# A change to a kernel

A Trainium2 kernel in raw Bass. Each change is traced through the code before it is run; then its result is given, and at the end why.

## The inputs

From the reference program:

~~~python
D_MODEL = 1024
BATCH = 1
SEQ = 256
DEPTH = 1
CHUNK = 64
N_MIXERS = 3
PLE_DIM = 256
D_FF = 4 * D_MODEL
NORM_EPS = 1e-6
SSM_GROUP = 16
SSM_GROUPS = D_MODEL // SSM_GROUP
SSM_STATE = 64
DT_MIN = 1e-3
DT_MAX = 1e-1
CONV_WIDTH = 3
FOX_HEAD_DIM = 64
FOX_HEADS = D_MODEL // FOX_HEAD_DIM
Q_BLOCK = 128
N_SSM_LAYERS = len(range(0, DEPTH, N_MIXERS))
N_CONV_LAYERS = len(range(1, DEPTH, N_MIXERS))
N_FOX_LAYERS = len(range(2, DEPTH, N_MIXERS))
DEPTH_2 = 2
GRID_W = 64
CTX_LEN = 256
HEAD_DIM = 64
BRANCH_WIDTH = D_MODEL // 2
FOURIER_GROUP_DIM = 64
FOURIER_GROUPS = BRANCH_WIDTH // FOURIER_GROUP_DIM
CONV_WIDTH_2 = BRANCH_WIDTH
CONV_KERNEL = 31
GQA_Q_HEADS = BRANCH_WIDTH // HEAD_DIM
GQA_GROUP = 4
GQA_KV_HEADS = GQA_Q_HEADS // GQA_GROUP
DIFF_QK_DIM = HEAD_DIM
DIFF_V_DIM = 2 * HEAD_DIM
DIFF_HEADS = BRANCH_WIDTH // DIFF_V_DIM
N_BRANCH = 4
FFN_HIDDEN = -(-8 * D_MODEL // (3 * 256)) * 256
ROPE_BASE = 10000.0
AXIS_ROT_DIM = HEAD_DIM // 2
EPS = 1e-6
def setup_inputs(seed=0):
    out = dict(first_inputs(seed))
    for name, value in second_inputs(seed + 1).items():
        if name != "x":
            out[name + "_2"] = value
    return out
def setup_inputs(seed=0):
    import zlib
    import numpy as np
    out = dict(_drawn_inputs(seed))
    spreads = {}
    factors = {'norm_ple': 8.0,
     'ssm_lam_re': 8.0,
     'ssm_lam_im': 2.874,
     'ssm_log_dt': 2.889,
     'ssm_b_re': 3.976,
     'ssm_b_im': 3.963,
     'ssm_c_re': 4.088,
     'ssm_c_im': 3.996,
     'norm_mix_2': 8.0,
     'conv_b_2': 8.0,
     'conv_ln_g_2': 8.0,
     'conv_ln_b_2': 8.0,
     'q_norm_2': 8.0,
     'k_norm_2': 8.0,
     'lam_q1_2': 4.267,
     'lam_k1_2': 3.067,
     'lam_q2_2': 3.862,
     'lam_k2_2': 5.504,
     'diff_norm_2': 8.0,
     'norm_ffn_2': 6.947,
     'final_norm_2': 2.908}
    for name, (base, spread) in spreads.items():
        noise = np.random.default_rng([zlib.crc32(name.encode()), seed]).standard_normal(out[name].shape)
        drawn = base * np.exp(spread * noise) if base else spread * noise
        out[name] = __import__('jax').numpy.asarray(drawn.astype(out[name].dtype))
    for name, factor in factors.items():
        out[name] = (out[name] * factor).astype(out[name].dtype)
    return out
~~~

## The kernel

This version passes the check below. Parts that the changes do not touch are left out, as marked.

~~~python
from contextlib import ExitStack, contextmanager
import numpy as np
import concourse.bass as bass
from concourse import mybir
F32 = mybir.dt.float32
F32R = mybir.dt.float32r
I32 = mybir.dt.int32
ALU = mybir.AluOpType
ACT = mybir.ActivationFunctionType
AX_X = mybir.AxisListType.X
P = 128
D = 1024
KD = D // P
# ... lines 14 to 18 left out
GROUPS, GH, STATE = 64, 16, 64
CH = 8
NCH = SEQ // CH
PAIRS = GROUPS // 2
# ... lines 23 to 31 left out
C_ID, C_DFT, C_DIM, C_ROPE, C_EYE, C_END = 0, 128, 1152, 1408, 1536, 1552
RING = 4
# ... lines 34 to 55 left out
class Tally:
    def __init__(self, eng, sem):
        self.eng, self.sem, self.n, self.it, self.per = eng, sem, 0, None, 0
    def add(self, ins):
        ins.then_inc(self.sem, 1)
        self.n += 1
        return ins
    def value(self):
        return self.n if self.it is None else self.it * self.per + self.n
    def wait(self):
        self.eng.wait_ge(self.sem, self.value())
    @contextmanager
    def loop(self, it, trips, per):
        start = self.n
        self.it, self.per = it, per
        yield
        assert self.n - start == per, (self.n - start, per)
        self.it, self.per, self.n = None, 0, start + trips * per
class Phase:
    def __init__(self, name, n, body, src, kts, cols, units=1):
        self.name, self.n, self.body, self.src, self.units = name, n, body, src, units
        self.kts, self.cols = kts, cols
def repeat(eng, trips, body, peel_first=False, peel_last=False):
# ... lines 79 to 88 left out
def build(nc, A, out):
    ctx = ExitStack()
    with ctx:
        base = [nc.sbuf_base]
        def at(name, shape, dt=F32, offset=None):
            off = base[0] if offset is None else offset
            off = (off + 31) // 32 * 32
            t = nc.alloc_sbuf_tensor_at(name, shape, dt, offset=off)
            size = 4
            for s in shape[1:]:
                size *= s
            if offset is None:
                base[0] = off + size
            return t, off, off + size
        def sb(name, shape, dt=F32):
            return at(name, shape, dt)[0]
        def sem(name):
            return ctx.enter_context(nc.semaphore(name))
        const = sb("const", [P, C_END])
        ones = sb("ones", [P, P])
# ... lines 109 to 111 left out
        sc = sb("sc", [P, KD, 2])
# ... lines 113 to 122 left out
        ident = const[:, C_ID:C_ID + P]
        gb = ctx.enter_context(nc.psum_tensor("gb", [P, 4, 512], F32))
        mb = ctx.enter_context(nc.psum_tensor("mb", [P, 4, 512], F32))
        def area(start, limit):
            o = [start]
            def take(name, shape, dt=F32):
                t, _, e = at(name, shape, dt, offset=o[0])
# ... lines 130 to 132 left out
            take.mark = o
# ... lines 134 to 138 left out
        lnat = part_a("lnat", [PAIRS, 4, P])
        sq32 = part_a("sq32", [NCH, D])
        part_b = area(arena0, arena0 + 20992)
        ksb = at("ksb", [GH, 32, P], F32, offset=part_b.mark[0])[0]
        F = part_b("F", [P, 2, 4, 2, CH, GH])
        tF = part_b("tF", [P, 8 * CH * GH])
        w1 = part_b("w1", [P, 4, 2, P])
        tE = part_b("tE", [P, 8 * (CH + 1) * GH])
        part_c = area(arena0 + 20992, arena0 + 32768)
        V = part_c("V", [P, NCH, 2, PAIRS])
        pwr = part_c("pwr", [P, CH, 2, PAIRS])
        tS = part_c("tS", [P, 3, 2, PAIRS])
        sst = part_c("sst", [NCH, 4, CH])
        part_d = area(arena0 + 32768, end)
        h32 = at("h32", [NCH, CH, D], F32, offset=part_d.mark[0])[0]
        E = part_d("E", [P, PAIRS, 2, CH + 1, GH])
        toep_at = part_d.mark[0]
        toep = part_d("toep", [P, GROUPS, P])
        hn = at("hn", [NCH, GROUPS, CH, GH], F32, offset=toep_at)[0]
        U = part_d("U", [P, GROUPS, NCH])
        s_at = part_d.mark[0]
        S = part_d("S", [P, NCH, 2, PAIRS])
        Bn = at("Bn", [P, 2, PAIRS, GH], F32, offset=s_at)[0]
        y_at = part_d.mark[0]
        ysb = part_d("ysb", [NCH, 2, CH, 8, GH])
        gainb = at("gainb", [NCH, D], F32, offset=y_at)[0]
        pw = part_d("pw", [P, CH + 1, 2, PAIRS])
# ... lines 166 to 171 stand in the diff
        part_m = area(arena1, end)
        th = part_m("th", [P, 2, 512])
        pr = part_m("pr", [P, 2, 512])
        diag = part_m("diag", [P, 4, P])
        sqr = part_m("sqr", [P, 4, 512])
        arena2 = part_m.mark[0]
# ... lines 178 to 184 left out
        assert cx_at >= part_p.mark[0]
# ... lines 186 to 189 left out
        cxnat = at("cxnat", [P, 2, D], F32, offset=cx_at)[0]
        PROBS = 6
        probs = at("probs", [P, PROBS, 512], F32, offset=arena1)[0]
        onat = at("onat", [P, 2, D], F32, offset=arena1)[0]
        sqr2 = over_pr("sqr2", [P, 4, 512])
        probt = at("probt", [P, 2, 512], F32, offset=arena1 + 12288)[0]
# ... lines 196 to 201 left out
        hid_at = part_2.mark[0]
        mix = part_2("mix", [P, KD, SEQ + CTX])
        lamv = at("lamv", [P, 4, 2 * 64], F32, offset=hid_at)[0]
        brh = part_2("brh", [P, 4, SEQ + CTX], F32R)
        brl = part_2("brl", [P, 4, SEQ + CTX], F32R)
        z_at = part_2.mark[0]
# ... lines 208 to 210 left out
        after_conv = z1.mark[0]
# ... lines 212 to 215 left out
        z2.mark[0] = after_conv
# ... lines 217 to 225 left out
        fhh = part_h("fhh", [P, FH, SEQ + CTX], F32R)
        fhl = part_h("fhl", [P, FH, SEQ + CTX], F32R)
        s_const = sem("const_loaded")
        s_nat = sem("naturals_loaded")
# ... lines 230 to 236 stand in the diff
        w_ready = sem("weights_lo_ready")
        mm_done = sem("half_block_multiplied")
        drained = [sem(f"unit_drained{i}") for i in range(2)]
        s_act = sem("act_step")
        s_dve = sem("dve_step")
        s_pool = sem("pool_step")
        s_ones = sem("ones_set")
# ... lines 244 to 258 left out
        s_E = sem("E_ready")
        s_ss = sem("squares_summed")
        s_h = sem("h_ready")
        s_U = sem("U_transposed")
# ... lines 263 to 268 stand in the diff
        s_Kd = sem("K_with_skip")
        s_T = sem("toeplitz_placed")
        s_T0 = sem("toeplitz_zeroed")
        s_Y = sem("Y_multiplied")
# ... lines 273 to 356 left out
        ada = [phase(f"ada{l}", 24, 4, lambda it, j, l=l: cols(wada[l], it * 1024 + j * 256), [KD] * 4, 256)
# ... lines 358 to 368 left out
        for l in range(LAYERS):
# ... lines 370 to 394 left out
            for half, (t0, nt, ns) in enumerate(((0, 12, (12,)), (12, 10, (8, 2)))):
# ... lines 396 to 402 left out
                q["f2", half] = phase(
                    f"ffn2_{l}{half}", 8, 4,
                    lambda it, j, t0=t0, nt=nt, f2v=f2v: f2v[:, t0:t0 + nt, bass.ds(it * 512 + j * P, P)],
                    [nt] * 4, P)
            L2.append(q)
        g0 = 0
        for p in phases:
            p.g0 = g0
            g0 += p.n
        ADA = p_glu.g0
        u0 = 0
        for p in phases[2:]:
            p.m0 = p.g0 - ADA
            p.u0 = u0
            u0 += p.n // p.units
        NBLK = g0
        kt_of = {}
        for p in phases:
            for i in range(p.n):
                kt_of[p.g0 + i] = p.kts[i % p.body]
        def rawv(slot, kt, ncol=256):
            return raw[:, slot, 0:kt * ncol].rearrange("p (k n) -> p k n", k=kt)
        def half_shape(p, j):
            return (p.kts[j], P) if p.cols == 256 else (p.kts[j] // 2, p.cols)
        def raw_half(p, j, h):
            kt, n = half_shape(p, j)
            r = rawv((p.g0 + j) % RING, p.kts[j], p.cols)
# ... lines 430 to 435 left out
        def load(sp, p, it):
            for j in range(p.body):
                g = p.g0 + j
                first = g + (it if isinstance(it, int) else 1) * p.body
# ... lines 440 to 446 stand in the diff
            if p.n > p.body:
                assert p.body % RING == 0
                eng.wait_ge(landed[g % RING], it * (p.body // RING * 16) + (g // RING + 1) * 16)
            else:
                eng.wait_ge(landed[g % RING], 16 * (g // RING + 1))
        block = ctx.enter_context(nc.Block())
        @block.sync
        def _(sp):
            sp.dma_start(const[:, :], A["consts"]).then_inc(s_const, 16)
# ... lines 456 to 464 left out
            sp.wait_ge(s_vz, 1)
            nd = 0
            for r, n, k in vec:
                sp.dma_start(vnat[r:r + k, 0, :], rows(n)).then_inc(s_nat, 16)
                nd += 1
            for l in range(LAYERS):
                sp.dma_start(vnat[0:TAPS * 4, 1 + l, :],
# ... lines 472 to 474 left out
            for n, k in vec3:
                sp.dma_start(vnat[r:r + k, 3, :], rows(n)).then_inc(s_nat, 16)
                r += k
                nd += 1
            sp.dma_start(lnat[:, 0, :], A["ssm_lam_re"][0].rearrange("(q g) p -> q (g p)", g=2)).then_inc(s_nat, 16)
            sp.dma_start(lnat[:, 1, :], A["ssm_lam_im"][0].rearrange("(q g) p -> q (g p)", g=2)).then_inc(s_nat, 16)
            sp.dma_start(lnat[:, 3, 0:2], A["ssm_log_dt"][0].rearrange("(q g) -> q g", g=2)).then_inc(s_nat, 16)
            nd += 3
            assert nd == NAT_SP
            for p in phases:
                if p.n // p.body >= 4:
                    repeat(sp, p.n // p.body, lambda it, p=p: load(sp, p, it), peel_first=(p is ada[0]))
                else:
                    for it in range(p.n // p.body):
                        load(sp, p, it)
            sp.wait_ge(s_out, 16 * 2)
# ... lines 491 to 500 left out
        def wait_drained(eng, p, it, j, more=0):
# ... lines 502 to 504 left out
        def it_min(it):
            return it if isinstance(it, int) else 0
# ... lines 507 to 515 left out
        def split_hi(act, g, h):
# ... lines 517 to 521 left out
            nc.scalar.copy(split_half(wh, p, j, h), raw_half(p, j, h)).then_inc(hi_ready, 1)
# ... lines 523 to 532 left out
        def gemm_act(act, p, evac, before=None):
            def turn(it):
                for j in range(p.body):
                    if before is not None:
                        before(it, j)
                    nxt = ahead(p, it, j)
                    if nxt is not None:
                        split_hi(act, nxt, 0)
                    evac(it, j)
                    if nxt is not None:
                        split_hi(act, nxt, 1)
# ... lines 544 to 584 left out
        def rsqrt(T1, ms, y, t, ib, total, scale, eps):
            def step(ins):
                T1.add(ins)
                T1.wait()
# ... lines 589 to 596 left out
        def rms_dve(dve, T1, n, dg, count, eps):
# ... lines 598 to 604 left out
            T1.wait()
            dve.sem_inc(s_dg, 1)
            dve.wait_ge(s_rb, n + 1)
        def squares(T1, ring, f, nf, ts, done=False):
# ... lines 609 to 611 left out
            T1.wait()
            ins = nc.vector.tensor_tensor(dst, xs, xs, ALU.mult)
            if f >= 2:
                T1.add(ins)
                T1.wait()
# ... lines 617 to 623 left out
        def operand_act(act, n, ring, shift=None):
            _, T, _ = NORMS[n]
            for k in range(KD):
                act.wait_ge(s_xn, op0[n] - KD + k + 1)
                if shift is None:
                    nc.scalar.copy(xh[:, k, 0:T], ring[:, k % 4, 0:T]).then_inc(s_xh, 1)
# ... lines 630 to 634 left out
        def norm_dve(dve, T1, n, gain, ring, dg, in_place=False, shift=None):
            _, T, _ = NORMS[n]
            rms_dve(dve, T1, n, dg, D, EPS)
            if in_place:
# ... lines 639 to 641 left out
                T1.wait()
# ... lines 643 to 684 left out
        def attend_pe(pe, l, kind):
            mine = items(l, kind)
            pe.wait_ge(s_qtc, TN[l, kind] + len(tlist(l, kind)))
            def scores(n):
                _, _, t, h, (k0, k1), c0 = ITEMS[n]
                for c in scores_of(n):
# ... lines 691 to 698 left out
                    nc.tensor.matmul(gb[:, c % 4, 0:k1 - k0], lhs, rhs, start=True, stop=True).then_inc(s_sm, 1)
# ... lines 700 to 733 left out
        def attend_act(act, l, kind):
# ... lines 735 to 745 left out
            def copies(n):
# ... lines 747 to 749 left out
                nc.scalar.copy(probt[:, n % 2, 0:nk(n)], mb[:, n % 2, 0:nk(n)]).then_inc(s_tc, 1)
# ... lines 751 to 755 left out
        def attend_dve(dve, D1, l, kind, o):
# ... lines 757 to 765 left out
            def difference(n):
# ... lines 767 to 769 left out
                D1.wait()
                D1.add(v.tensor_scalar(mx[:, 2, (c + 1) % 8:(c + 1) % 8 + 1], mx[:, 2, (c + 1) % 8:(c + 1) % 8 + 1],
                                       lamb[:, l:l + 1], None, ALU.mult))
                D1.wait()
                p0, p1 = probs[:, c % PROBS, 0:nk(n)], probs[:, (c + 1) % PROBS, 0:nk(n)]
                D1.add(v.tensor_scalar(p1, p1, mx[:, 2, (c + 1) % 8:(c + 1) % 8 + 1], None, ALU.mult))
                D1.wait()
                v.scalar_tensor_tensor(p0, p0, mx[:, 2, c % 8:c % 8 + 1], p1, ALU.mult, ALU.add).then_inc(s_wd, 1)
            def outs(n):
                _, _, t, h, _, c = ITEMS[n]
                if kind == "g":
                    D1.add(v.reciprocal(mx[:, 2, c % 8:c % 8 + 1], mx[:, 1, c % 8:c % 8 + 1]))
                    D1.wait()
# ... lines 783 to 920 left out
        def branch4(pe, l, b, before=None):
# ... lines 922 to 972 left out
        def ffn2_pe(pe, p, T):
            def turn(it):
                for j in range(p.body):
                    m, kt = p.m0 + j, p.kts[j]
                    wait_drained(pe, p, it, j)
                    o = unit_view(p, j, T)
                    for k in range(kt):
                        h, kk = divmod(k, kt // 2)
                        if kk == 0:
                            pe.wait_ge(w_ready, it * (2 * p.body) + (2 * m + h + 1))
                            H, L = split_half(wh, p, j, h), split_half(wl, p, j, h)
                        XH, XL = fhh[:, k, 0:T], fhl[:, k, 0:T]
                        nc.tensor.matmul(o, H[:, kk, :], XH, start=(k == 0), stop=False)
                        nc.tensor.matmul(o, H[:, kk, :], XL, start=False, stop=False)
                        ins = nc.tensor.matmul(o, L[:, kk, :], XH, start=False, stop=(k == kt - 1))
                        if kk == kt // 2 - 1:
                            ins.then_inc(mm_done, 1)
            repeat(pe, p.n // p.body, turn)
        def layer_act(act, l):
# ... lines 992 to 997 left out
            for s_ in range(nt // 2):
                i = s_ + 2 * l
                act.wait_ge(s_d1, i + 1)
                nc.scalar.copy(dft1[:, :, :], mb[:, :, :]).then_inc(s_d1c, 1)
# ... lines 1002 to 1004 left out
                for f in range(4):
                    nc.scalar.copy(brh[:, f, s_ * SEQ:(s_ + 1) * SEQ], mb[:, f, 0:SEQ]).then_inc(s_brh, 1)
# ... lines 1007 to 1015 left out
            for f in range(4):
                act.wait_ge(s_cs, 4 * l + f + 1)
                nc.scalar.copy(brh[:, f, 0:T], sqr2[:, f, 0:T]).then_inc(s_brh, 1)
# ... lines 1019 to 1032 left out
            for k in range(KD):
                nc.scalar.copy(xh[:, k, 0:T], mix[:, k, 0:T]).then_inc(s_mh, 1)
# ... lines 1035 to 1043 left out
        def ffn1_act(act, l, half, i, T):
# ... lines 1045 to 1059 left out
            for it in range(trips):
                for j in range(p.body):
                    nxt = ahead(p, it, j)
# ... lines 1063 to 1067 left out
        def back_act(act, l, b):
            T = layer_T(l)
            act.wait_ge(s_ott, 2 * l + b - 1)
            for f in range(4):
# ... lines 1072 to 1074 left out
                else:
                    nc.scalar.copy(brh[:, f, 0:T], src).then_inc(s_brh, 1)
        def layer_dve(dve, D1, l):
# ... lines 1078 to 1081 left out
            def step(ins):
                D1.add(ins)
                D1.wait()
# ... lines 1085 to 1102 left out
            D1.wait()
            def taps(k0, k1):
                for k in range(k0, k1):
                    for f in range(4):
# ... lines 1107 to 1112 left out
                        else:
                            dve.wait_ge(s_dve, D1.n - 3)
# ... lines 1115 to 1140 left out
            D1.wait()
            dve.sem_inc(s_cy, 1)
# ... lines 1143 to 1161 left out
            def head_norm(t_, w, ntk, gain):
# ... lines 1163 to 1169 left out
                D1.wait()
# ... lines 1171 to 1178 left out
                D1.wait()
            def rotate(t_, w):
# ... lines 1181 to 1193 left out
                D1.wait()
            def meanwhile(b, steps, share):
# ... lines 1196 to 1199 left out
                D1.wait()
                dve.sem_inc(s_qn, 1)
# ... lines 1202 to 1211 left out
            dve.sem_inc(s_oh, 1)
# ... lines 1213 to 1219 left out
            dve.sem_inc(s_qv, 1)
# ... lines 1221 to 1228 left out
            D1.wait()
# ... lines 1230 to 1234 left out
            D1.wait()
            dve.sem_inc(s_oh, 1)
            back_dve(dve, l, 3)
            branch_dve(3)
            D1.wait()
            dve.sem_inc(s_mx, 1)
# ... lines 1241 to 1264 left out
            for half in range(2):
                for i in range(1 + half):
                    p, f0 = q["f1", half, i], ffn_pair0(l, half, i)
                    t0 = 4 * 2 * i if half else 0
                    for it in range(p.n // p.body):
                        for j in range(0, p.body, 2):
# ... lines 1271 to 1278 left out
                            dve.sem_inc(drained[unit(p, j + 1)[0]], 1)
                            dve.sem_inc(s_fp, 1)
# ... lines 1281 to 1285 left out
            D1.wait()
            dve.sem_inc(s_res, 1)
# ... lines 1288 to 1300 left out
        def _(act):
# ... lines 1302 to 1309 left out
            act.dma_start(gainb[:, :], A["norm_mix"][0, :].partition_broadcast(NCH)).then_inc(s_bd, 16)
            act.dma_start(Db, A["ssm_d"][0].rearrange("(k g h) -> k g h", k=4, h=GH)
                          .partition_broadcast(GH)).then_inc(s_bd, 16)
# ... lines 1313 to 1316 left out
            nc.scalar.copy(sm[:, 0:3, :], mb[:, 1, 0:96].rearrange("p (a q) -> p a q", a=3)).then_inc(s_params, 1)
            act.wait_ge(s_params, 1)
            A1.add(nc.scalar.activation(sm[:, 3, :], sm[:, 2, :], ACT.Exp))
            A1.wait()
            act.sem_inc(s_dt, 1)
            nc.scalar.copy(vecs[:, :], mb[:, 0, :]).then_inc(s_params, 1)
            nc.scalar.copy(Ct[:, 0, :, :], mb[:, 2, :].rearrange("p (q h) -> p q h", h=GH)).then_inc(s_params, 1)
            nc.scalar.mul(Ct[:, 1, :, :], mb[:, 3, :].rearrange("p (q h) -> p q h", h=GH), -1.0).then_inc(s_params, 1)
            act.wait_ge(s_params, 4)
            A1.add(nc.scalar.activation(sc[:, :, 0:1], vecs[:, V_C:V_C + 8].rearrange("p (k o) -> p k o", o=1),
                                        ACT.Tanh, scale=0.5))
            A1.add(nc.scalar.activation(sc[:, :, 1:2], vecs[:, V_CC:V_CC + 8].rearrange("p (k o) -> p k o", o=1),
# ... lines 1329 to 1333 left out
            A1.wait()
            act.sem_inc(s_sin, 1)
            act.wait_ge(s_h32, 16)
            for j in range(CH):
                if j:
                    A1.wait()
                A1.add(nc.scalar.activation(sq32[:, :], h32[:, j, :], ACT.Square, accum_out=sst[:, 0, j:j + 1]))
            A1.wait()
            act.sem_inc(s_ss, 1)
            act.wait_ge(s_xt, 1)
            nc.scalar.copy(x[:, :, 0:SEQ], gb[:, :, :].rearrange("p b (k t) -> p (b k) t", k=2)).then_inc(s_x1, 1)
            act.wait_ge(s_pw, 1)
            for j in range(CH):
# ... lines 1347 to 1359 stand in the diff
                act.wait_ge(s_w1t, q + 1)
                if q >= 4:
# ... lines 1362 to 1369 stand in the diff
            act.wait_ge(s_T0, 1)
            for r in range(8):
                act.wait_ge(s_K, r + 1)
                if r == 4:
                    act.wait_ge(s_T, 16 * CH)
                g0_ = 8 * (r % 4)
# ... lines 1376 to 1390 stand in the diff
                    act.wait_ge(s_xl, d - 1)
                nc.scalar.copy(gl[:, d % 2, 0, :], yview(d)).then_inc(s_y, 1)
                nc.scalar.activation(gl[:, d % 2, 1, :], yview(d), ACT.Square).then_inc(s_y2, 1)
            def gelu_b(d):
# ... lines 1395 to 1398 left out
                nc.scalar.copy(xh[:, d, 0:SEQ], gl[:, d % 2, 3, :]).then_inc(s_xh, 1)
            for d in range(KD):
# ... lines 1401 to 1403 left out
                for b in range(2):
                    nc.scalar.copy(ysb[:, d % 2, :, b::2, :].rearrange("p j g h -> p g j h"),
                                   mb[0:NCH, 2 * (d % 2) + b, :].rearrange("p (g j h) -> p g j h", j=CH, h=GH))\
# ... lines 1407 to 1419 left out
            def relu(it, j):
# ... lines 1421 to 1424 left out
                nc.scalar.copy(hidh[:, bass.ds(it * 8 + 2 * j, 2), :], two(pr, j % 2, SEQ)).then_inc(s_rq, 1)
# ... lines 1426 to 1428 left out
            nc.scalar.copy(pth[:, :, :], mb[:, 3, :].rearrange("p (k t) -> p k t", k=2)).then_inc(s_ph, 1)
# ... lines 1430 to 1433 left out
            nc.scalar.copy(x[:, :, SEQ:SEQ + CTX], gb[:, :, :].rearrange("p b (k t) -> p (b k) t", k=2))\
# ... lines 1435 to 1447 left out
            for a in range(2):
                act.wait_ge(s_ot, a + 1)
                nc.scalar.copy(onat[:, a, :], mb[:, 2 * a:2 * a + 2, :].rearrange("p b n -> p (b n)")).then_inc(s_oc, 1)
# ... lines 1451 to 1453 left out
        def _(pool):
            nc.gpsimd.memset(vnat[:, :, :], 0.0).then_inc(s_vz, 1)
            nc.gpsimd.memset(ones[:, :], 1.0).then_inc(s_ones, 1)
            P1 = Tally(pool, s_pool)
# ... lines 1458 to 1461 left out
            for r in range(8):
                q = slice(4 * r, 4 * r + 4)
                pj = [pwr[:, :, ri, q].rearrange("p j q -> p q j").unsqueeze(3).to_broadcast([P, 4, CH, GH])
                      for ri in range(2)]
                bh = [Bb[:, ri, q, :].unsqueeze(2).to_broadcast([P, 4, CH, GH]) for ri in range(2)]
                tmp = tF[:, 0:4 * CH * GH].rearrange("p (q j h) -> p q j h", q=4, h=GH)
                if r >= 2:
                    pool.wait_ge(s_w1t, 4 * (r - 1))
                for ri, op in ((0, ALU.subtract), (1, ALU.add)):
                    Fr = F[:, r % 2, :, ri, :, :]
                    P1.add(nc.gpsimd.tensor_tensor(Fr, pj[0], bh[ri], ALU.mult))
                    P1.add(nc.gpsimd.tensor_tensor(tmp, pj[1], bh[1 - ri], ALU.mult))
                    P1.wait()
                    ins = nc.gpsimd.tensor_tensor(Fr, Fr, tmp, op)
                    if ri == 0:
                        P1.add(ins)
                        P1.wait()
                ins.then_inc(s_F, 1)
# ... lines 1480 to 1485 stand in the diff
                        m = p.m0 + j
                        for h in range(2):
                            pool.wait_ge(hi_ready, it * (2 * p.body) + (2 * m + h + 1))
                            nc.gpsimd.tensor_tensor(split_half(wl, p, j, h), raw_half(p, j, h),
                                                    split_half(wh, p, j, h).bitcast(F32), ALU.subtract)\
                                .then_inc(w_ready, 1)
                repeat(pool, p.n // p.body, turn)
        def gemm_pe(pe, p, T, X, need=None):
            def turn(it):
                for j in range(p.body):
                    m = p.m0 + j
                    kb = j % p.units
                    kt = p.kts[j]
                    if kb == 0:
                        wait_drained(pe, p, it, j)
                    g = gview(p, j, T)
                    for b in range(2):
                        pe.wait_ge(w_ready, it * (2 * p.body) + (2 * m + b + 1))
                        H, L = split_half(wh, p, j, b), split_half(wl, p, j, b)
                        for k in range(kt):
                            if need is not None and b == 0:
                                need(it, j, k)
                            XH, XL = X(j, kb * kt + k)
                            st, sp_ = kb == 0 and k == 0, kb == p.units - 1 and k == kt - 1
                            nc.tensor.matmul(g[:, b, :], H[:, k, :], XH, start=st, stop=False)
                            nc.tensor.matmul(g[:, b, :], H[:, k, :], XL, start=False, stop=False)
                            ins = nc.tensor.matmul(g[:, b, :], L[:, k, :], XH, start=False, stop=sp_)
                        ins.then_inc(mm_done, 1)
            repeat(pe, p.n // p.body, turn, peel_first=True)
# ... lines 1515 to 1520 stand in the diff
                    if a < 2 else None
            pe.wait_ge(s_ldt, 1)
            nc.tensor.transpose(mb[:, 1, 64:96], lnat[:, 2, :], ident[0:PAIRS, 0:PAIRS])
            for a in range(4):
                nc.tensor.transpose(mb[:, 0, a * P:a * P + P], vnat[:, a, :], ident)
            pe.wait_ge(s_cnat, 16 * 16)
            for ri in range(2):
                for r in range(4):
                    ins = nc.tensor.transpose(mb[:, 2 + ri, r * P:r * P + P], cnat[:, ri, r, :], ident)
            ins.then_inc(s_pt, 1)
            pe.wait_ge(s_xnat, 16)
            for k in range(KD):
                for a in range(2):
# ... lines 1534 to 1561 stand in the diff
                ins = nc.tensor.transpose(mb[:, g // 16, (g % 16) * NCH:(g % 16) * NCH + NCH],
                                          hn[:, g, :, :], ident[0:NCH, 0:NCH])
            ins.then_inc(s_U, 1)
            def w1_transposes(q):
# ... lines 1566 to 1569 left out
                for ri in range(2):
                    ins = nc.tensor.transpose(gb[:, 1 + q % 2, ri * P:ri * P + P],
                                              F[:, (q // 4) % 2, q % 4, ri, :, :], ident)
                ins.then_inc(s_w1t, 1)
            def v_products(q):
                pe.wait_ge(s_w1, q + 1)
                for ri in range(2):
                    for g in range(2):
                        c = (q % 8) * 64 + ri * 32
                        ins = nc.tensor.matmul(mb[64 * g:64 * g + 64, q // 8, c:c + NCH],
                                               w1[:, q % 4, ri, 64 * g:64 * g + 64], U[:, 2 * q + g, :],
                                               start=True, stop=True)
                ins.then_inc(s_w1u, 1)
            pe.wait_ge(s_Uc, 1)
            for q in range(PAIRS + 1):
                if q < PAIRS:
# ... lines 1586 to 1593 stand in the diff
                    pe.wait_ge(s_E, r // 2 + 1)
                if r >= 2:
                    pe.wait_ge(s_Kc, r - 1)
                for gg in range(8):
                    g = 8 * r + gg
                    q, h = g // 2, slice(64 * (g % 2), 64 * (g % 2) + 64)
                    o = mb[0:GH, 2 * (r % 2) + gg % 2, (gg // 2) * P:(gg // 2) * P + P]
# ... lines 1601 to 1611 stand in the diff
            def y_products(d):
                if d >= 2:
                    pe.wait_ge(s_Yc, 2 * (d - 1))
                for gg in range(8):
                    g = 8 * d + gg
                    q, h = g // 2, slice(64 * (g % 2), 64 * (g % 2) + 64)
                    o = mb[0:NCH, 2 * (d % 2) + gg % 2, (gg // 2) * P:(gg // 2) * P + P]
                    nc.tensor.matmul(o, U[:, g, :], toep[:, g, :], start=True, stop=False)
                    nc.tensor.matmul(o, S[h, :, 0, q], E[h, q, 0, 1:CH + 1, :], start=False, stop=False)
                    ins = nc.tensor.matmul(o, S[h, :, 1, q], E[h, q, 1, 1:CH + 1, :], start=False, stop=True)
                ins.then_inc(s_Y, 1)
            def y_transposes(d):
# ... lines 1624 to 1627 left out
                for j in range(CH):
                    ins = nc.tensor.transpose(o[:, :, j], ysb[:, d % 2, j, :, :], ident[0:NCH, 0:NCH])
# ... lines 1630 to 1637 left out
            def operand(n):
                def need(it, j, k):
                    if j == 0 and it_min(it) == 0 and isinstance(it, int):
# ... lines 1641 to 1645 left out
            def hidden(it, j, k):
                if k == 0 and isinstance(it, int):
# ... lines 1648 to 1650 left out
            for k in range(2):
                for a in range(2):
                    ins = nc.tensor.transpose(mb[:, 3, k * 256 + a * P:k * 256 + a * P + P],
                                              pnat[:, a, k * P:k * P + P], ident)
# ... lines 1655 to 1682 left out
        def _(dve):
            D1 = Tally(dve, s_dve)
            v = nc.vector
            def step(ins):
                D1.add(ins)
                D1.wait()
# ... lines 1689 to 1696 left out
            v.tensor_copy(lnat[:, 2, :].rearrange("p (g s) -> p g s", g=2),
                          lnat[:, 3, 0:2].unsqueeze(2).to_broadcast([PAIRS, 2, STATE])).then_inc(s_ldt, 1)
# ... lines 1699 to 1705 left out
            turn = 2 * np.pi
# ... lines 1707 to 1714 left out
            dve.sem_inc(s_ang, 1)
# ... lines 1716 to 1720 left out
            dve.sem_inc(s_sc, 1)
# ... lines 1722 to 1733 left out
            dve.sem_inc(s_pw, 1)
# ... lines 1735 to 1751 left out
            cf = [sm[:, k, :].unsqueeze(2).to_broadcast([P, PAIRS, GH]) for k in (15, 17)]
            tmp = tE[:, 0:PAIRS * GH].rearrange("p (q h) -> p q h", h=GH)
            cmul(Bb[:, 0, :, :], Bb[:, 1, :, :], Bn[:, 0, :, :], Bn[:, 1, :, :], cf[0], cf[1], tmp)
            dve.sem_inc(s_Bb, 1)
            rsqrt(D1, sst[:, 1, :], sst[:, 2, :], sst[:, 3, :], sst[:, 0, :], sst[:, 0, :], 1.0 / D, EPS)
            for j in range(CH):
                D1.add(v.scalar_tensor_tensor(hn[:, :, j, :], h32[:, j, :].rearrange("p (g h) -> p g h", h=GH),
                                              sst[:, 2, j:j + 1], gainb[:, :].rearrange("p (g h) -> p g h", h=GH),
                                              ALU.mult, ALU.mult))
            D1.wait()
            dve.sem_inc(s_h, 1)
            dve.wait_ge(s_params, 4)
            for r in range(4):
                q = slice(8 * r, 8 * r + 8)
                pj = [pw[:, :, ri, q].rearrange("p j q -> p q j").unsqueeze(3).to_broadcast([P, 8, CH + 1, GH])
                      for ri in range(2)]
                ch = [Ct[:, ri, q, :].unsqueeze(2).to_broadcast([P, 8, CH + 1, GH]) for ri in range(2)]
                tmp = tE[:, :].rearrange("p (q j h) -> p q j h", q=8, h=GH)
# ... lines 1770 to 1773 left out
                dve.sem_inc(s_E, 1)
            step(v.tensor_tensor(Db, Db, const[0:GH, C_EYE:C_END].unsqueeze(1).unsqueeze(1)
                                 .to_broadcast([GH, 4, 16, GH]), ALU.mult))
            D1.add(v.tensor_copy(tS[:, 0, :, :], pw[:, CH, 0, :].unsqueeze(1).to_broadcast([P, 2, PAIRS])))
# ... lines 1778 to 1798 stand in the diff
                                       vecs[:, V_BADA + 48 * l:V_BADA + 48 * l + 48].unsqueeze(2)
                                       .to_broadcast([P, 48, 2]), ALU.add))
            D1.wait()
            dve.sem_inc(s_mod, 1)
# ... lines 1803 to 1818 left out
            def gated_residual(p, T):
                trips = p.n // p.body
                def turn(it):
                    for j in range(0, p.body, 2):
                        s = (j // 2) % 2
                        wait_drained(dve, p, it, j, 1)
                        step(v.tensor_scalar(two(pr, s, T), two(th, s, T), 0.5, 0.5, ALU.mult, ALU.add))
                        multiplied(dve, p, it, j + 1)
                        b, n, per = unit(p, j + 1)
                        v.tensor_tensor(two(pr, s, T), two(pr, s, T), gview(p, j + 1, T), ALU.mult)\
                            .then_inc(drained[b], 1)
                        wait_drained(dve, p, it, j + 1, 1)
                        f = it * p.body + j
                        D1.add(v.tensor_tensor(x[:, f:f + 2, 0:T], x[:, f:f + 2, 0:T], two(pr, s, T), ALU.add))
                        squares(D1, sqr, f, 2, slice(0, T), done=(f + 2 == KD))
                for it in range(trips):
                    turn(it)
                D1.wait()
                dve.sem_inc(s_res, 1)
# ... lines 1838 to 1858 left out
            dve.sem_inc(s_res, 1)
# ... lines 1860 to 1865 left out
            dve.sem_inc(s_res, 1)
# ... lines 1867 to 1876 left out
            dve.sem_inc(s_lm, 1)
# ... lines 1878 to 1883 left out
            D1.wait()
# ... lines 1885 to 1887 left out
            dve.sem_inc(s_res, 1)
# ... lines 1889 to 1907 left out
~~~

## The check

Each version is built for the chip and then run in the instruction-level simulator with its race detector on. The run must end, and the outputs must be finite and agree with the reference within bounds. A version can fail by a data race, a semaphore race, a deadlock, NaN or inf, wrong values, a read of memory that it has not written, or a refusal by the build. The simulator fills memory that was never written with NaN and refuses most reads of bytes that still belong to an earlier tile.

## Change 1, to the kernel above

~~~diff
--- before.py
+++ after.py
@@ -166,6 +166,7 @@
         Bb = part_d("Bb", [P, 2, PAIRS, GH])
         Ct = part_d("Ct", [P, 2, PAIRS, GH])
         sm = part_d("sm", [P, 24, PAIRS])
+        adac = at("adac", [P, 2, 2, 256], F32, offset=part_d.mark[0])[0]
         gl = part_d("gl", [P, 2, 4, SEQ])
         adat = part_d("adat", [2, 2, 256])
         Db = x[0:GH, 0:4, SEQ:SEQ + 256].rearrange("p k (g h) -> p k g h", h=GH)
@@ -230,7 +231,9 @@
         s_h32 = sem("x_by_chunk_loaded")
         s_bd = sem("b_and_broadcasts_loaded")
         landed = [sem(f"landed{i}") for i in range(RING)]
-        ada_used = sem("ada_block_used")
+        ada_pe = sem("ada_block_multiplied")
+        ada_dve = sem("ada_block_summed")
+        s_dr = sem("ada_sums_reduced")
         s_ac = sem("ada_block_copied")
         s_at = sem("ada_block_transposed")
         hi_ready = sem("weights_hi_ready")
@@ -263,6 +266,7 @@
         s_Uc = sem("U_copied")
         s_V = sem("V_multiplied")
         s_Vc = sem("V_copied")
+        s_sk = sem("scan_constants_ready")
         s_S = sem("states_ready")
         s_K = sem("K_multiplied")
         s_Kc = sem("K_copied")
@@ -440,7 +444,7 @@
                 if first >= ADA + RING:
                     sp.wait_ge(w_ready, it * (2 * p.body) + 2 * (g - RING - ADA + 1))
                 elif first >= RING:
-                    sp.wait_ge(ada_used, it * p.body + (g - RING + 1))
+                    sp.wait_ge(ada_dve if j % 2 else ada_pe, it * 2 + ((g - RING) // 2 + 1))
                 sp.dma_start(rawv(g % RING, p.kts[j], p.cols), p.src(it, j)).then_inc(landed[g % RING], 16)
         def has_landed(eng, p, it, j):
             g = p.g0 + j
@@ -1347,13 +1351,13 @@
                 A1.add(nc.scalar.copy(pwr[:, j, :, :], pw[:, CH - 1 - j, :, :]))
             A1.wait()
             act.sem_inc(s_pwr, 1)
-            def ada_copy(it, c):
-                act.wait_ge(ada_used, it * 4 + (c + 1))
-                if c + it_min(it) >= 2:
-                    act.wait_ge(s_at, it * 4 + (c - 1))
-                nc.scalar.copy(adat[:, c % 2, :], gb[0:2, 3, 0:256]).then_inc(s_ac, 1)
-            for j in range(4):
-                ada_copy(0, j)
+            def ada_copy(it, t):
+                act.wait_ge(ada_pe, it * 2 + (t + 1))
+                if t >= 2:
+                    act.wait_ge(s_at, it * 2 + (t - 1))
+                nc.scalar.copy(adat[:, t % 2, :], gb[0:2, 3, 0:256]).then_inc(s_ac, 1)
+            for t in range(3):
+                ada_copy(0, t)
             act.wait_ge(s_U, 1)
             nc.scalar.copy(U[:, :, :], mb[:, :, :].rearrange("p b (g c) -> p (b g) c", c=NCH)).then_inc(s_Uc, 1)
             for q in range(PAIRS):
@@ -1362,8 +1366,8 @@
                     act.wait_ge(s_w1u, q - 3)
                 nc.scalar.copy(w1[:, q % 4, :, :], gb[:, 1 + q % 2, 0:256].rearrange("p (r m) -> p r m", r=2))\
                     .then_inc(s_w1, 1)
-                if q % 2:
-                    ada_copy(0, 4 + q // 2)
+                if q % 4 == 3 and q >= 16:
+                    ada_copy(0, 3 + (q - 16) // 4)
             act.wait_ge(s_w1u, PAIRS)
             nc.scalar.copy(V[:, :, :, :].rearrange("p c r q -> p q r c"),
                            mb[:, :, :].rearrange("p b (q r c) -> p (b q) r c", r=2, c=NCH)).then_inc(s_Vc, 1)
@@ -1376,15 +1380,16 @@
                 nc.scalar.copy(ksb[:, g0_:g0_ + 8, :].rearrange("p (g b) m -> p g b m", b=2),
                                mb[0:GH, 2 * (r % 2):2 * (r % 2) + 2, :].rearrange("p b (g m) -> p g b m", m=P))\
                     .then_inc(s_Kc, 1)
+                if r < 5:
+                    ada_copy(0, 7 + r)
                 if r % 4 == 3:
-                    act.wait_ge(s_Kd, r + 1)
+                    act.wait_ge(s_Kd, r // 4 + 1)
                     for ji in range(CH):
                         act.dma_start(toep[GH * ji:GH * ji + GH, 32 * (r // 4):32 * (r // 4) + 32, GH * ji:P],
                                       ksb[:, :, 0:P - GH * ji]).then_inc(s_T, 16)
-                ada_copy(0, 20 + r)
-            with act.Fori(1, 6) as it:
-                for j in range(4):
-                    ada_copy(it, 24 + j)
+            with act.Fori(0, 6) as it:
+                for h in range(2):
+                    ada_copy(it, 12 + h)
             def gelu_a(d):
                 act.wait_ge(s_Yt, d + 1)
                 if d >= 2:
@@ -1480,6 +1485,20 @@
                 pool.wait_ge(s_F, r + 1)
             pool.wait_ge(s_U, 1)
             nc.gpsimd.memset(toep[:, :, :], 0.0).then_inc(s_T0, 1)
+            pool.wait_ge(s_sk, 1)
+            pool.wait_ge(s_Vc, 1)
+            g = nc.gpsimd
+            for c in range(NCH - 1):
+                cur, nxt = S[:, c, :, :], S[:, c + 1, :, :]
+                P1.add(g.tensor_tensor(tS[:, 2, 0, :], cur[:, 1, :], tS[:, 1, 0, :], ALU.mult))
+                P1.add(g.tensor_tensor(tS[:, 2, 1, :], cur[:, 0, :], tS[:, 1, 1, :], ALU.mult))
+                P1.add(g.tensor_tensor(nxt, cur, tS[:, 0, :, :], ALU.mult))
+                P1.wait()
+                P1.add(g.tensor_tensor(nxt, nxt, V[:, c, :, :], ALU.add))
+                P1.wait()
+                P1.add(g.tensor_tensor(nxt, nxt, tS[:, 2, :, :], ALU.add))
+                P1.wait()
+            pool.sem_inc(s_S, 1)
             for p in phases[2:]:
                 def turn(it, p=p):
                     for j in range(p.body):
@@ -1515,6 +1534,7 @@
         @block.tensor
         def _(pe):
             pe.wait_ge(s_const, 16)
+            pe.wait_ge(s_ones, 1)
             pe.wait_ge(s_nat, 16 * NAT_SP)
             for a in range(3):
                 nc.tensor.transpose(mb[:, 1, 32 * a:32 * a + 32], lnat[:, a, :], ident[0:PAIRS, 0:PAIRS]) \
@@ -1534,28 +1554,40 @@
                     ins = nc.tensor.transpose(gb[:, k // 2, (k % 2) * 256 + a * P:(k % 2) * 256 + a * P + P],
                                               xnat[:, a, k * P:k * P + P], ident)
             ins.then_inc(s_xt, 1)
-            def ada_transposes(it, c):
-                pe.wait_ge(s_ac, it * 4 + (c + 1))
+            def ada_transposes(it, t):
+                pe.wait_ge(s_ac, it * 2 + (t + 1))
                 for b in range(2):
-                    ins = nc.tensor.matmul(gb[:, 0, bass.ds(it * 16 + (4 * c + 2 * b), 2)],
-                                              adat[:, c % 2, b * P:b * P + P], ident[0:2, 0:2], start=True, stop=True)
-                ins.then_inc(s_at, 1)
-            def ada_block(l, it, j):
-                p, c = ada[l], 24 * l + j
+                    nc_ = nc.tensor.matmul(gb[:, 0, bass.ds(it * 16 + (8 * t + 2 * b), 2)],
+                                           adat[:, t % 2, b * P:b * P + P], ident[0:2, 0:2], start=True, stop=True)
+                nc_.then_inc(s_at, 1)
+            def ada_reduce(it, t):
+                pe.wait_ge(ada_dve, it * 2 + (t + 1))
+                for b in range(2):
+                    for s in range(2):
+                        ins = nc.tensor.matmul(gb[:, 0, bass.ds(it * 16 + (8 * t + 4 + 2 * b + s), 1)],
+                                               adac[:, t % 2, s, b * P:b * P + P], ones[:, 0:1],
+                                               start=True, stop=True)
+                ins.then_inc(s_dr, 1)
+            def ada_pair(l, it, h):
+                p, t, j = ada[l], 12 * l + h, 2 * h
                 has_landed(pe, p, it, j)
-                if c + it_min(it):
-                    pe.wait_ge(s_ac, it * 4 + c)
+                if t + it_min(it):
+                    pe.wait_ge(s_ac, it * 2 + t)
                 W = rawv((p.g0 + j) % RING, KD)
                 for k in range(KD):
                     ins = nc.tensor.matmul(gb[0:2, 3, 0:256], sc[:, k, :], W[:, k, :],
                                            start=(k == 0), stop=(k == KD - 1))
-                ins.then_inc(ada_used, 1)
-                if c + it_min(it):
-                    ada_transposes(it, c - 1)
+                ins.then_inc(ada_pe, 1)
+                if t + it_min(it):
+                    ada_transposes(it, t - 1)
+                if isinstance(it, int) and 2 * it + t == 3:
+                    ada_reduce(0, 0)
+                if not isinstance(it, int) or 2 * it + t >= 3:
+                    ada_reduce(it, t - 2)
             pe.wait_ge(s_sc, 1)
             pe.wait_ge(s_x1, 1)
-            for j in range(4):
-                ada_block(0, 0, j)
+            for t in range(3):
+                ada_pair(0, t // 2, t % 2)
             pe.wait_ge(s_h, 1)
             pe.wait_ge(s_params, 4)
             for g in range(GROUPS):
@@ -1586,8 +1618,9 @@
                     w1_transposes(q)
                 if q:
                     v_products(q - 1)
-                if q % 2 and q < PAIRS:
-                    ada_block(0, 1 + q // 8, (q // 2) % 4)
+                if q % 4 == 3 and 16 <= q < PAIRS:
+                    t = 3 + (q - 16) // 4
+                    ada_pair(0, t // 2, t % 2)
             pe.wait_ge(s_Vc, 1)
             for r in range(8):
                 if r % 2 == 0:
@@ -1601,11 +1634,14 @@
                     nc.tensor.matmul(o, Bb[h, 0, q, :], E[h, q, 0, 0:CH, :], start=True, stop=False)
                     ins = nc.tensor.matmul(o, Bb[h, 1, q, :], E[h, q, 1, 0:CH, :], start=False, stop=True)
                 ins.then_inc(s_K, 1)
-                ada_block(*((0, 5, r) if r < 4 else (1, 0, r - 4)))
-            with pe.Fori(1, 6) as it:
-                for j in range(4):
-                    ada_block(1, it, j)
-            ada_transposes(0, 47)
+                if r < 5:
+                    ada_pair(0, (7 + r) // 2, (7 + r) % 2)
+            with pe.Fori(0, 6) as it:
+                for h in range(2):
+                    ada_pair(1, it, h)
+            ada_transposes(0, 23)
+            ada_reduce(0, 22)
+            ada_reduce(0, 23)
             pe.wait_ge(s_S, 1)
             pe.wait_ge(s_T, 16 * CH * 2)
             pe.wait_ge(s_Kc, 8)
@@ -1778,21 +1814,40 @@
             D1.add(v.tensor_scalar(tS[:, 1, 0, :], pw[:, CH, 1, :], -1.0, None, ALU.mult))
             D1.add(v.tensor_copy(tS[:, 1, 1, :], pw[:, CH, 1, :]))
             step(v.memset(S[:, 0, :, :], 0.0))
-            dve.wait_ge(s_Vc, 1)
-            with dve.Fori(0, NCH - 1) as c, D1.loop(c, NCH - 1, 5):
-                cur, nxt = S[:, bass.ds(c, 1), :, :], S[:, bass.ds(c + 1, 1), :, :]
-                D1.add(v.tensor_tensor(tS[:, 2:3, 0, :], cur[:, :, 1, :], tS[:, 1:2, 0, :], ALU.mult))
-                D1.add(v.tensor_tensor(tS[:, 2:3, 1, :], cur[:, :, 0, :], tS[:, 1:2, 1, :], ALU.mult))
-                step(v.tensor_tensor(nxt, cur, tS[:, 0:1, :, :], ALU.mult))
-                step(v.tensor_tensor(nxt, nxt, V[:, bass.ds(c, 1), :, :], ALU.add))
-                step(v.tensor_tensor(nxt, nxt, tS[:, 2:3, :, :], ALU.add))
-            dve.sem_inc(s_S, 1)
-            for r in range(8):
-                dve.wait_ge(s_Kc, r + 1)
-                g0_ = 8 * (r % 4)
-                v.tensor_tensor(ksb[:, g0_:g0_ + 8, 0:GH], ksb[:, g0_:g0_ + 8, 0:GH],
-                                Db[:, r // 2, 8 * (r % 2):8 * (r % 2) + 8, :], ALU.add).then_inc(s_Kd, 1)
-            dve.wait_ge(s_at, 48)
+            dve.sem_inc(s_sk, 1)
+            def ada_sums(l):
+                p = ada[l]
+                def turn(it, off=0):
+                    for h in range(2):
+                        t, j = 12 * l + 2 * off + h, 2 * h + 1
+                        g = p.g0 + j + 4 * off
+                        dve.wait_ge(landed[g % RING], it * 16 + (g // RING + 1) * 16)
+                        if t >= 2:
+                            dve.wait_ge(s_dr, it * 2 + (t - 1))
+                        W = rawv((p.g0 + j) % RING, KD)
+                        for k in range(KD):
+                            for s in range(2):
+                                a, w, c = adac[:, t % 2, s, :], W[:, k, :], sc[:, k, s:s + 1]
+                                if k == 0:
+                                    D1.add(v.tensor_scalar(a, w, c, None, ALU.mult))
+                                    continue
+                                dve.wait_ge(s_dve, D1.value() - 1)
+                                ins = v.scalar_tensor_tensor(a, w, c, a, ALU.mult, ALU.add)
+                                if k < KD - 1 or s == 0:
+                                    D1.add(ins)
+                        ins.then_inc(ada_dve, 1)
+                turn(0)
+                with dve.Fori(0, 5) as it, D1.loop(it, 5, 4 * KD - 2):
+                    turn(it, 1)
+            ada_sums(0)
+            for r in range(2):
+                dve.wait_ge(s_Kc, 4 * r + 4)
+                v.tensor_tensor(ksb[:, :, 0:GH].rearrange("p (a g) h -> p a g h", a=2),
+                                ksb[:, :, 0:GH].rearrange("p (a g) h -> p a g h", a=2),
+                                Db[:, 2 * r:2 * r + 2, :, :], ALU.add).then_inc(s_Kd, 1)
+            ada_sums(1)
+            dve.wait_ge(s_at, 24)
+            dve.wait_ge(s_dr, 24)
             for l in range(LAYERS):
                 D1.add(v.tensor_tensor(mod[:, l, :, :],
                                        gb[:, 0, 96 * l:96 * l + 96].rearrange("p (c s) -> p c s", s=2),
~~~

### Trace

1. Hunks in order.
 - `adac`, [P,2,2,256] F32, 4096 bytes at `part_d.mark[0]`. `gl` then takes the same start.
 - `ada_used` becomes `ada_pe` and `ada_dve`; `s_dr` and `s_sk` are added.
 - The SP load waits on `ada_dve if j % 2 else ada_pe`.
 - ACT: `ada_copy` runs per pair of blocks, and `s_Kd` is waited in units of four r.
 - Pool: the state scan (S, V, tS) arrives.
 - PE: an `s_ones` wait, `ada_pair`, `ada_reduce` into gb bank 0, and new call sites.
 - DVE: the scan goes, `ada_sums` arrives, two `Kd` adds replace eight, and the final waits are 24 and 24.

2. Pair numbering. Let T = 2·it + t.
 - PE calls: `for t in range(3)` gives 0..2. q=19,23,27,31 give `3 + (q - 16) // 4` = 3,4,5,6. r=0..4 give 7..11. `Fori(0, 6)` with t = 12+h gives 12..23.
 - ACT copies: 0..2, then the same q values give 3..6, `7 + r` gives 7..11, then 12..23.
 - 24 pairs on each side, in the same order.

3. Output columns.
 - Pair T holds blocks 2T and 2T+1, that is, four 128-column chunks of two samples each, so 8 columns from 8T.
 - Transposes write `it*16 + 8t + 2b`, two wide: 8T..8T+3. Reduces write `8t + 4 + 2b + s`, one wide: 8T+4..8T+7.
 - T=23 ends at 191, which matches `96 * l` for two layers.
 - A start=True write clears only the bank's bits and leaves other columns' data, as the Trainium skill's PSUM page states. Each group here is a single matmul, so nothing is lost.

4. Are all reduces issued once?
 - T=3 (it=1, t=1): `2 * it + t == 3` calls `ada_reduce(0, 0)`, then `ada_reduce(1, -1)`, which is pair 1 at column 16-8+4=12, slot -1%2=1. Both are right.
 - T=4 reduces 2, a middle T=12 reduces 10, and T=23 reduces 21. The tail lines add 22 and 23.
 - `s_dr` ends at 24, and `s_at` ends at 24 after `ada_transposes(0, 23)`. The DVE's final waits agree.

5. The sums' arithmetic.
 - `a = w*c` at k=0, then `(w*c)+a`. The matmul with lhsT `adac[:, slot, s, 128 cols]` and rhs `ones[:, 0:1]` sums over partitions. That equals the sum over p and k of sc·W.
 - `ones` is memset by Pool before `s_ones`; PE now waits on it. All operands are F32 in SBUF and start at partition 0, so no input pair straddles quadrants.
 - `sc` was complete when the DVE itself raised `s_sc`.

6. Tally count. Each h issues 16 instructions, and the last one goes to `ada_dve`, so 15 are added; two h give 30 = `4 * KD - 2`. The loop's assertion holds, and `turn(0)` also adds 30 outside the loop.

7. Does `D1.value() - 1` order the accumulation? Instruction (k,s) needs (k-1,s), which is two back. Waiting for all but the newest counted instruction covers it. At h=1, k=1, s=0 the uncounted last instruction of h=0 does not enter the count, and (0,0) is covered. Closed.

8. Does `ada_dve` cover (k=7, s=0)? The final instruction (7,1) waits only for those up to (6,1), and carries the increment.
 - The Trainium skill calls VectorE's queue strict FIFO, with the next op not starting until the pipe empties unless it is not held. It warns that this does not make a same-engine read-after-write visible without a semaphore.
 - Here the reader is PE, after the later instruction has completed. (7,1) covers 256 elements and is behind (7,0) in that FIFO, so its completion comes after (7,0)'s. It remains the thinnest ordering in the change.

9. Slot reuse of `adac`.
 - DVE pair T waits `s_dr >= T-1`, so reduce T-2 is finished. T=2: off=1, t=2, value 1. l=1 first: t=12, value 11.
 - PE reduce T-2 waits `ada_dve >= T-1`. Producer and consumer agree.

10. Ring. Block g waits for block g-4: `(g - RING) // 2 + 1`.
 - g=4: `ada_pe>=1`; g=5: `ada_dve>=1`; g=23: `ada_dve>=10`; g=24 in the second phase: it·2+11.
 - g=48 and 49, if issued with integer trips as `gated_residual` suggests: 23 of each, that is, pair 22.
 - DVE's landed value for off=1, j=1, it=0 is g=5, 32; for l=1, g=29, 128. Both are the load counts.

11. Deadlock in the early part. SP is in order: block 5 holds block 6 until the DVE finishes pair 0.
 - PE pairs 0..2 need blocks 0, 2, 4 only, and block 4 precedes block 5.
 - PE then does U, w1 and v products up to q=19 without the sums. The DVE needs only `s_params` and its own earlier work on the printed lines (lines 1770 to 1773 are left out), so it reaches pair 0. Pair 3 on PE then reduces 0 and 1, freeing DVE pairs 2 and 3.

12. Deadlock around `s_Kd`. DVE finishes `ada_sums(0)` before the first Kd add, and its pair 11 needs `s_dr>=10`, which PE gives in pair 11 at r=4.
 - PE at r=4 needs `s_Kc>=3` and `s_ac>=11`. ACT at r=3 makes copy 10 before `act.wait_ge(s_Kd, r // 4 + 1)`; the added `ada_copy(0, 7 + r)` stands above that wait.
 - So PE passes r=4, DVE ends pair 11, sees `s_Kc>=4`, raises `s_Kd` to 1, and ACT goes on to r=4 and copy 11.
 - The second add waits `s_Kc>=8`, and the r=5..7 copies need no ada work. PE pair 12 waits `s_ac>=12`, met by copy 11. The cycle does not exist.

13. adat and gb bank 3. Pair T waits `s_ac>=T` before overwriting bank 3. Copy T waits `s_at>=T-1`, given in PE's pair T-1. T=3: `s_at>=2`, from pair 2. ACT and PE never meet in bank 3.

14. Kd shapes. `ksb[:, :, 0:GH]` split a=2 is [16,2,16,16]; `Db[:, 2 * r:2 * r + 2]` is the same. Group order equals the old `r // 2`, `8 * (r % 2)` indexing. ACT's r=4 overwrite still waits for `s_T`.

15. Pool scan.
 - Three products, `P1.wait()`, add V, wait, add tS[2], wait; 31 trips fill S[1..31]. Signs and constants are those of the removed loop.
 - `s_sk` follows the `step` that waits for tS and S[0]. `s_Vc` follows ACT's V copy. All operands are SBUF and each core stays in its own partitions.
 - The toep memset precedes the scan, so `s_T0` is not held back by it. `s_S` follows a complete wait.

16. `adac` against `gl`. ACT writes `gl` after `s_Yt`, whose PE work follows the last reduces on PE's in-order queue. Other overlays of these bytes, if any, are in left-out lines.

17. Weighing. Counts, columns, slots and the r=3/r=4 handshake all close. The riskiest new access is PE's read of `adac` s=0 behind `ins.then_inc(ada_dve, 1)`, closed by FIFO completion on the DVE and `pe.wait_ge(ada_dve, it * 2 + (t + 1))`. Should it fail after all, a reported race there is the likeliest form. The forecast is a pass.

Verdict before the run: it passes the check (chance of passing: 77 in 100).

### Result

The version passed the check.

## Why change 1 passed

A near version deadlocked:

~~~text
DeadlockException: Deadlock detected!
simulate(): machine quiescent with 43 timeline(s) still parked — deadlock:
  core 0 I-17575: parked on SemWait { wait: SyncWait { sync_type: semaphore, id: 110, ant_name: Some("ada_sums_reduced"), wait_mode: sem_ge_reg, wait_value: None, wait_reg: Some("DVE_tmp_17572") }, receive_overhead_ns: 7 }
  core 0 I-21287: parked on SemWait { wait: SyncWait { sync_type: semaphore, id: 108, ant_name: Some("ada_block_multiplied"), wait_mode: sem_ge_reg, wait_value: None, wait_reg: Some("SP_tmp_219") }, receive_overhead_ns: 0 }
[cut]
~~~

From that version to this one:

~~~diff
--- before.py
+++ after.py
@@ -1381,4 +1381,6 @@
                                mb[0:GH, 2 * (r % 2):2 * (r % 2) + 2, :].rearrange("p b (g m) -> p g b m", m=P))\
                     .then_inc(s_Kc, 1)
+                if r < 5:
+                    ada_copy(0, 7 + r)
                 if r % 4 == 3:
                     act.wait_ge(s_Kd, r // 4 + 1)
@@ -1386,6 +1388,4 @@
                         act.dma_start(toep[GH * ji:GH * ji + GH, 32 * (r // 4):32 * (r // 4) + 32, GH * ji:P],
                                       ksb[:, :, 0:P - GH * ji]).then_inc(s_T, 16)
-                if r < 5:
-                    ada_copy(0, 7 + r)
             with act.Fori(0, 6) as it:
                 for h in range(2):
~~~

The easiest place to break is the ring of waits around r=3 and r=4.

- PE's pair 11, issued at r=4, waits `s_ac` ≥ 11, which needs copy 10.
- The DVE's pair 11 closes `ada_sums(0)`. It needs `s_dr` ≥ 10, and the tenth reduce is issued in PE's pair 11.
- Only after `ada_sums(0)` does the DVE raise `s_Kd`.

In this version ACT makes copy 10 with `ada_copy(0, 7 + r)` above `act.wait_ge(s_Kd, r // 4 + 1)`. Copy 10 needs only `ada_pe` ≥ 11 and `s_at` ≥ 9, both from PE's pair 10 or earlier, so ACT can always make it.

The near version put that copy below the `s_Kd` wait and its `dma_start` calls. ACT waited for the DVE, the DVE for PE's reduce and PE for ACT's copy. The message fits: I-17575, on a `DVE_tmp` register, is parked on `ada_sums_reduced`. I-21287, on an `SP_tmp` register, is parked on `ada_block_multiplied`, likely block 26 needing `ada_pe` ≥ 12. The PE and ACT entries are cut.

The deciding rule comes from the code: the wait order forms the cycle, and each queue stops at its wait.

The trace in hindsight. The forecast was right. Step 12 decided it: it walked PE at r=4, copy 10, `s_dr` ≥ 10 and `s_Kd`, and named the order of the copy and the wait, which is the near version's only difference. 

Step 10 guessed integer trips for g=48 and 49; step 11 rested on left-out DVE lines; step 16 left open other overlays of `adac`'s bytes and took PE's raising of `s_Yt` from unprinted lines. The pass settles these for the checker's run. Step 8's doubt, that completion of the last sum covers the s=0 sum, is settled only for the simulator and its race detector; the chip is not run.

To carry over. When a change makes one engine finish a whole series before raising a semaphore that it used to raise early, list what the series' last item needs from other engines, and check that each of them issues its share before waiting on that semaphore.
